# A change to a kernel

A Trainium2 kernel in raw Bass. Each change is traced through the code before it is run; then its result is given, and at the end why.

## The inputs

From the reference program:

~~~python
D_MODEL = 1024
BATCH = 1
SEQ = 512
DEPTH = 1
MEM_LEN = 256
EPS = 1e-6
NEG_INF = -1e30
BIG = 1e30
NSA_HEADS = 16
NSA_GROUPS = 4
NSA_HPG = NSA_HEADS // NSA_GROUPS
NSA_DH = 64
NSA_SCALE = NSA_DH ** -0.5
CMP_BLOCK = 32
CMP_STRIDE = 16
CMP_HIDDEN = 128
SEL_BLOCK = 64
SEL_TOPK = 16
N_LOCAL_FORCED = 2
WINDOW = 512
SEL_QBLOCK = 32
WIN_QBLOCK = 128
ML_HEADS = 4
ML_DH = 128
ML_CHUNK = 64
CONV_WIDTH = 4
MEM_HEADS = 4
MEM_DH = 128
MEM_SCALE = MEM_DH ** -0.5
D_FF = -(-8 * D_MODEL // (3 * 256)) * 256
N_BRANCH = 3
NSA_Q = NSA_HEADS * NSA_DH
NSA_KV = NSA_GROUPS * NSA_DH
ML_W = ML_HEADS * ML_DH
MEM_W = MEM_HEADS * MEM_DH
IN_SPLITS = (NSA_Q, 6 * NSA_KV, 3 * NSA_HEADS, 3 * ML_W, 2 * ML_HEADS, ML_W, MEM_W, N_BRANCH * D_MODEL)
IN_WIDTH = NSA_Q + 6 * NSA_KV + 3 * NSA_HEADS + 3 * ML_W + 2 * ML_HEADS + ML_W + MEM_W + N_BRANCH * D_MODEL
DEPTH_2 = 2
N_MIXERS = 2
POOL_WINDOWS = (2, 4, 8, 16)
N_POOL_GROUPS = len(POOL_WINDOWS)
CONV_KERNEL = 31
LN_EPS = 1e-5
def setup_inputs(seed=0):
    out = dict(first_inputs(seed))
    for name, value in second_inputs(seed + 1).items():
        if name != "x":
            out[name + "_2"] = value
    return out
def setup_inputs(seed=0):
    import zlib
    import numpy as np
    out = dict(_drawn_inputs(seed))
    spreads = {}
    factors = {'cmp_pe_k': 64.0,
     'ml_conv_b': 16.502,
     'g_mem': 4.814,
     'pool_b_2': 5.307,
     'conv_b_pw1_2': 8.0,
     'conv_b_dw_2': 4.986,
     'conv_ln_g_2': 3.067,
     'conv_ln_b_2': 8.0,
     'conv_b_pw2_2': 5.831,
     'cmp_w1_k': 3.752,
     'cmp_w2_k': 3.827,
     'cmp_pe_v': 8.0,
     'ml_head_g': 7.723}
    for name, (base, spread) in spreads.items():
        noise = np.random.default_rng([zlib.crc32(name.encode()), seed]).standard_normal(out[name].shape)
        drawn = base * np.exp(spread * noise) if base else spread * noise
        out[name] = __import__('jax').numpy.asarray(drawn.astype(out[name].dtype))
    for name, factor in factors.items():
        out[name] = (out[name] * factor).astype(out[name].dtype)
    return out
~~~

## The kernel

This version passes the check below. Parts that the changes do not touch are left out, as marked.

~~~python
from contextlib import ExitStack
import numpy as np
import concourse.bass as bass
from concourse import mybir
F32 = mybir.dt.float32
F32R = mybir.dt.float32r
ALU = mybir.AluOpType
ACT = mybir.ActivationFunctionType
AX_X = mybir.AxisListType.X
P = 128
T = 512
D = 1024
KT = D // P
TT = T // P
MEM = 256
MT = MEM // P
UC = 256
UNIT = KT * UC
# ... lines 19 to 22 left out
GROUPS, HPG, DH = 4, 4, 64
NC = (T - 32) // 16 + 1
NCP = NC + 1
# ... lines 26 to 29 left out
POOL_PAD = 8
NEG = -1e30
C_KV, C_GATE, C_QK, C_V, C_IF, C_O, C_QMEM, C_MERGE = 1024, 2560, 2608, 3632, 4144, 4152, 4664, 5176
# ... lines 33 to 38 left out
    ROW[_name] = NROWS
    NROWS += _count
# ... lines 41 to 52 stand in the diff
SCHEDULE = [("unit", u) for u in range(6)]
for _h in range(4):
    SCHEDULE += [("mem_scores", _h), ("unit", 6 + 2 * _h), ("mem_turn", _h), ("unit", 7 + 2 * _h), ("mem_out", _h)]
# ... lines 56 to 65 stand in the diff
PER_FFN = 2 * UP_STEPS + 12
U_FFN = [0] * 5
# ... lines 68 to 76 left out
STEPS = [(br, qb, hh) for br in range(2) for qb in range(TT) for hh in range(HPG)]
NS = len(STEPS)
S_BANK = (2, 3)
OUT_BANK = (7, 1)
# ... lines 81 to 89 stand in the diff
for _u in range(N_UNITS):
    _s = 2 if _u in FIRST_UP else (_u + _flip) % 2
    NEED.append(max(_last.get(_s, -1) + 1, _u - 2 if _s == 2 else 0))
    SLOT.append(_s)
# ... lines 94 to 111 left out
        self.sem, self.n, self.made = sem, 0, 0
# ... lines 113 to 120 left out
        self.base, self.per, self.made = self.n, per, 0
# ... lines 122 to 132 left out
    for qb in range(TT):
# ... lines 134 to 145 left out
def layout(inputs):
    arrays = dict(inputs)
    w_in = np.asarray(arrays["w_in"])[0]
    gates = np.zeros((D, 2 * P), w_in.dtype)
# ... lines 150 to 158 left out
def build(nc, A, const_in, invcount_in, out):
    with ExitStack() as ctx:
        def sem(name):
            return ctx.enter_context(nc.semaphore(name))
        base = (nc.sbuf_base + 63) // 64 * 64
        limit = nc.sbuf_usable_end
        def at(name, shape, off, dt=F32):
            n = 4
            for s in shape[1:]:
                n *= s
            assert off + n <= limit, (name, off, n, limit)
            return nc.alloc_sbuf_tensor_at(name, shape, dt, offset=off)
        KB = 1024
# ... lines 172 to 178 left out
        raw = [at(f"w_raw{s}", [P, UNIT], W0 + 8 * KB * s) for s in range(2)]
        AR = W0 + 48 * KB
        w_hi = [at(f"w_hi{s}", [P, UNIT], off, F32R) for s, off in enumerate((W0 + 16 * KB, W0 + 24 * KB, AR + 32 * KB))]
        w_lo = [at(f"w_lo{s}", [P, UNIT], off, F32R) for s, off in enumerate((W0 + 32 * KB, W0 + 40 * KB, AR + 116 * KB + 64))]
# ... lines 183 to 196 left out
        v_sw = [at("v_sel", [P, TT, UC], PE0), at("v_win", [P, TT, UC], PE0 + 4 * KB)]
        gate = at("nsa_gate", [P, TT, 48], PE0 + 8 * KB)
# ... lines 199 to 201 left out
        WK = PE0 + 14 * KB + 32
# ... lines 203 to 213 left out
        KM = WK + 17 * KB
        k_mem = at("k_mem", [P, 4, MEM], KM)
        v_mem = at("v_mem", [P, MT, T], KM + 4 * KB)
        q_mem = at("q_mem", [P, 4, T], KM + 8 * KB)
# ... lines 218 to 225 left out
        k_stage = [[at("k_sel_high", [P, 2, T], WK + 33 * KB, F32R), at("k_sel_low", [P, 2, T], WK, F32R)],
                   [at("k_win_high", [P, 2, T], WK + 37 * KB, F32R), at("k_win_low", [P, 2, T], WK + 4 * KB, F32R)]]
        qk_in = at("qk_in", [P, 8, T + 3], WK)
# ... lines 229 to 255 left out
        kc_st = [at(f"k_cmp_{part}", [P, NCP], WK + 38 * KB + 128 * i, F32R) for i, part in enumerate(("high", "low"))]
# ... lines 257 to 260 left out
        cg_c = nst[:, 48:64]
        nmax = nst[:, 64:96]
# ... lines 263 to 268 stand in the diff
        ma = [at(f"merge_acc{t}", [P, T], WK + (36 + 2 * t) * KB) for t in range(2)]
        X = at("x", [P, KT, T], AR)
        x_tok2 = at("x_tok_again", [P, TT, D], AR + 16 * KB)
# ... lines 272 to 290 left out
        fg = at("final_gain", [P, D], AR + 16 * KB)
        junk3 = at("final_junk", [P, T], AR + 36 * KB)
# ... lines 293 to 299 stand in the diff
        x_in_place = sem("x_in_place")
        rows_in_place = sem("rows_in_place")
        w_landed = [sem("w_landed0"), sem("w_landed1")]
        w_hi_ready = sem("w_hi_ready")
        w_lo_ready = sem("w_lo_ready")
        w_used = sem("w_used")
# ... lines 306 to 317 left out
        evac_act = sem("evac_act")
# ... lines 319 to 337 left out
        ml_const = sem("ml_const")
# ... lines 339 to 362 left out
        kd_landed = sem("k_group_landed")
        q_high = sem("q_first_high_ready")
        q_split = sem("q_split_ready")
        c_s = sem("c_scores_ready")
# ... lines 367 to 380 left out
        s_or = sem("attn_out_read")
        y_done = sem("y_group_done")
# ... lines 383 to 388 stand in the diff
        mg_gate = sem("merge_gate_ready")
        mg_used = sem("merge_gate_used")
# ... lines 391 to 437 left out
        w_in_t = tiles_of(w_in)
# ... lines 439 to 447 left out
        NEXT = [("post", ("norm_g_2", 0)), ("half", None), ("half", ("norm_g_2", 3)), ("half", None), ("last", None)]
# ... lines 449 to 454 left out
        def _(sp):
            def load(u2, s, src, k, n):
                if not isinstance(u2, int) or u2 > 0:
                    sp.wait_ge(w_landed[s], 16)
                    sp.wait_ge(w_lo_ready, u2 * 2 + (s - 1))
                sp.dma_start(raw[s][:, 0:k * n].rearrange("p (k c) -> p k c", c=n), src).then_inc(w_landed[s], 16)
            sp.dma_start(cid[:, :], const_in[:, 0:256]).then_inc(const_in_place, 16)
            for m in range(MT):
                sp.dma_start(mem_tok[:, m, :], A["mem"][0][m * P:(m + 1) * P, :]).then_inc(mem_in_place, 16)
            for t in range(TT):
                sp.dma_start(x_tok[:, t, :], x_rows[:, t, :]).then_inc(x_in_place, 16)
            for u, (w, c, n, kind) in enumerate(UNITS):
                load(u // 2, u % 2, src_fixed[w][:, :, c:c + n], KT, n)
                if u == 4:
                    sp.wait_ge(tok_turned, 16)
                    for b, name in enumerate(("cmp_w1_k", "cmp_w1_v")):
                        for half in range(2):
                            sp.dma_start(cmp_w1[b][DH * half:DH * (half + 1), :, :],
                                         A[name][0][16 * half:16 * half + 16].rearrange("l d h -> d l h")).then_inc(w1_landed, 16)
                if u == 12:
                    sp.wait_ge(evac_act, 10)
                    sp.wait_ge(evac_dve, DVE_EVACS[10])
                    for b in range(2):
                        for i in range(2):
                            sp.dma_start(k_scratch[b, i].rearrange("(t p) n -> p t n", p=P), k_stage[b][i][:, :, :].bitcast(F32)
# ... lines 480 to 497 stand in the diff
                for s in range(2):
                    sp.wait_ge(gt_stored[s], 16 + 16 * GATE_TILES * GROUPS // 2)
                if isinstance(c, int):
                    sp.wait_ge(y_done, GROUPS)
# ... lines 502 to 508 stand in the diff
                merge_loads(c)
            for n in range(4):
                load((U_WOUT + n) // 2, n % 2, wout_t[:, :, n * UC:(n + 1) * UC], KT, UC)
                if n == 1:
                    sp.wait_ge(w_used, U_WOUT)
                    sp.dma_start(x_tok2[:, :, :], x_rows).then_inc(x_again, 16)
            for f in range(5):
# ... lines 516 to 525 left out
                if f == 1:
                    for n in range(2):
                        load((U_POOL + n) // 2, n, pool_t[:, 4 * n:4 * n + 4, :], 4, UC)
                    sp.wait_ge(w_used, U_POOL)
# ... lines 530 to 537 left out
            sp.wait_ge(w_used, N_UNITS)
            sp.dma_start(fg[:, :], A["final_g_2"].rearrange("(o d) -> o d", o=1).to_broadcast([P, D])).then_inc(fg_landed, 16)
            for t in range(TT):
                sp.wait_ge(fin_y, t + 1)
                sp.dma_start(out[0].rearrange("(t p) d -> p t d", p=P)[:, t, :], o_tok[:, t, :]).then_inc(stored, 16)
            sp.wait_ge(stored, 16 * TT)
# ... lines 544 to 553 stand in the diff
                if NEED[u] > 0:
                    act.wait_ge(w_used, NEED[u])
                nc.scalar.activation(w_hi[SLOT[u]][:, 0:n], raw[s][:, 0:n], ACT.Copy).then_inc(w_hi_ready, 1)
# ... lines 557 to 559 left out
            def root_of_sum(n):
                act.wait_ge(sumsq, n)
                nc.scalar.activation(rb[:, :], bank[SUM_BANK][:, :], ACT.Sqrt, bias=eps, scale=1.0 / D).then_inc(root, 1)
# ... lines 563 to 568 left out
            def hi_part(src, j, gain=1.0):
                nc.scalar.activation(h_hi[:, j, :], src, ACT.Copy, scale=gain).then_inc(h_hi_s, 1)
# ... lines 571 to 597 left out
            def load_small():
# ... lines 599 to 602 left out
                for half in range(2):
                    act.dma_start(gate_b[32 * half:32 * half + 4, half:half + 1],
                                  A["ml_gate_b"][0][4 * half:4 * half + 4].rearrange("(a b) -> a b", b=1)).then_inc(ml_const, 16)
            def evacuate(u):
                w, c, n, kind = UNITS[u]
                b0, b1 = bank[2 * (u % 2)], bank[2 * (u % 2) + 1]
                act.wait_ge(w_used, u + 1)
                v0 = b0[:, :].rearrange("p (t c) -> p t c", c=UC)
                v1 = b1[:, :].rearrange("p (t c) -> p t c", c=UC)
                cp = ACT.Copy
# ... lines 613 to 616 left out
                elif kind == "q_mem":
                    ins = nc.scalar.activation(q_mem[:, 2 * (u - 4), :], b0[:, :], cp)
                elif kind in ("kc", "vc"):
                    for g in range(2):
                        rows_ = b0[DH * g:DH * (g + 1), :]
# ... lines 622 to 630 stand in the diff
                    act.wait_ge(ml_const, 32)
                    for i in range(2):
                        ins = nc.scalar.activation(if_row[i][:, :], b0[32 * i:32 * i + 4, :], ACT.Identity,
# ... lines 634 to 651 stand in the diff
                act.wait_ge(mem_m, h + 1)
# ... lines 653 to 657 left out
            def mem_turn(h):
                act.wait_ge(mem_t, h + 1)
                nc.scalar.activation(pt_mem[:, 0, :], bank[6][:, :], ACT.Copy).then_inc(mem_ta, 1)
            def mem_out(h):
                act.wait_ge(mem_o, h + 1)
                nc.scalar.activation(ymem[0][:, h, :], bank[4][:, :], ACT.Copy).then_inc(mem_yh, 1)
            def cmp_hidden(b):
                act.wait_ge(cmp_h, b + 1)
                nc.scalar.activation(hid_c[:, :, :], bank[5][:, 0:4 * NC].rearrange("p (g n) -> p g n", n=NC), ACT.Silu).then_inc(cmp_hs, 1)
# ... lines 667 to 672 left out
            def ml_rows(_):
# ... lines 674 to 676 left out
            def ml_cols(_):
                act.wait_ge(g_turned, 1)
                nc.scalar.activation(emt, bank[7][:, 16:32], ACT.Exp, scale=-1.0).then_inc(emt_ready, 1)
            def ml_scores(h):
# ... lines 681 to 685 left out
            def ml_out(h):
# ... lines 687 to 695 left out
            def ml_norm(half):
# ... lines 697 to 700 left out
            def ml_turn(_):
# ... lines 702 to 718 left out
            for s in range(2):
                act.sem_inc(gt_stored[s], 16)
            with act.Fori(0, GROUPS) as g:
                high_in_loop(g * 2 + U_NSA // 2, 1, 1)
                act.wait_ge(w_used, g * 4 + (U_NSA + 1))
# ... lines 724 to 729 stand in the diff
                    act.wait_ge(s_m, g * NS + (i + 1))
                    nc.scalar.activation(prob[i % 4][:, 0:n], prob[i % 4][:, 0:n], ACT.Exp, bias=nmax[:, i:i + 1], scale=-1.0,
                                         accum_out=psum_row[:, i:i + 1]).then_inc(s_e, 1)
                def turn_step(i):
                    if i % 2 == 0:
                        br, qb, hh = STEPS[i]
                        n = P * (qb + 1)
# ... lines 737 to 751 stand in the diff
                    if i == 3:
                        act.wait_ge(c_sh, g + 1)
# ... lines 754 to 774 stand in the diff
                for b in range(3):
                    nc.scalar.activation(mg[b][:, :, :], mg[b][:, :, :], ACT.Sigmoid).then_inc(mg_gate, 1)
                high_in_loop(c + (U_MERGE // 2 + 1), 0, 0)
            merge(0)
            with act.Fori(1, 4) as c:
                merge(c)
            for n in range(4):
# ... lines 782 to 784 left out
                if n >= 2:
                    for q in range(4):
                        j = 4 * (n - 2) + q
                        act.wait_ge(x_turned, j + 1)
                        nc.scalar.activation(X[:, j, :], bank[TURN_BANK[q]][:, :], ACT.Copy).then_inc(x_kept, 1)
                act.wait_ge(w_used, U_WOUT + n + 1)
# ... lines 791 to 797 left out
            for f in range(5):
                event = R_EVENT[f] if f < 4 else 9
                slot = SLOT[U_FFN[f] + 2]
# ... lines 801 to 849 left out
                if f == 3:
# ... lines 851 to 890 left out
                    act.wait_ge(w_used, U_PW2 + 4)
# ... lines 892 to 900 left out
            act.wait_ge(fin_sum, 1)
# ... lines 902 to 910 stand in the diff
                nc.gpsimd.tensor_tensor(w_lo[d][:, :], raw[u % 2][:, :], w_hi[d][:, :].bitcast(F32), ALU.subtract).then_inc(w_lo_ready, 1)
            for u in range(NFIX + 1):
# ... lines 913 to 919 stand in the diff
            pool.wait_ge(inv_landed, 16)
            for j in range(KT):
                c0 = POOL_PAD - (1 << (j // 2))
# ... lines 923 to 927 left out
            pool.wait_ge(w_lo_ready, U_PW1 + 1)
# ... lines 929 to 931 left out
        def _(pe):
# ... lines 933 to 947 left out
            def pair_products(slots, x, banks, ready):
                for k in range(KT):
                    ready(k)
                    for s, b in zip(slots, banks):
                        for t in range(2):
                            c = k * UC + t * P
                            wh, wl = w_hi[s][:, c:c + P], w_lo[s][:, c:c + P]
                            out_ = bank[b + t][:, :]
# ... lines 956 to 960 left out
            def token_products(s, cols, x, tiles, b0):
                for t in range(tiles):
                    out_ = bank[b0 + t // 2][:, UC * (t % 2):UC * (t % 2) + cols]
# ... lines 964 to 999 left out
            def unit(u):
                w, c, n, kind = UNITS[u]
                s, b0 = u % 2, 2 * (u % 2)
# ... lines 1003 to 1041 left out
            def cmp_hidden(b):
# ... lines 1043 to 1049 left out
                for r in range(16):
                    ins = nc.tensor.matmul(bank[5][:, 0:4 * NC].rearrange("p (g n) -> p g n", n=NC), cmp_w1[b][:, r, :],
# ... lines 1052 to 1058 stand in the diff
                ins.then_inc(gate_turned, 1)
            def cmp_out(b):
# ... lines 1061 to 1071 left out
            def ml_cols(_):
# ... lines 1073 to 1079 left out
            def ml_scores(h):
                if h == 0:
# ... lines 1082 to 1085 left out
                    pe.wait_ge(ml_const, 64)
# ... lines 1087 to 1089 left out
                for sb in range(TT):
                    n = TT * h + sb
                    if n >= 2:
                        pe.wait_ge(s_masked, n - 1)
                    nc.tensor.matmul(bank[5 + n % 2][:, 0:T - P * sb], qk_in[:, 4 + h, 3 + P * sb:3 + P * (sb + 1)],
# ... lines 1095 to 1101 stand in the diff
                    for sb in range(tb + 1):
                        c = (P + 1) * (tb % 2)
# ... lines 1104 to 1106 left out
            def ml_turn(_):
                pe.wait_ge(evac_act, NFIX)
# ... lines 1109 to 1113 left out
            steps = {"unit": unit, "mem_scores": mem_scores, "mem_turn": mem_turn, "mem_out": mem_out, "cmp_hidden": cmp_hidden,
                     "cmp_out": cmp_out, "gate_turn": gate_turn, "ml_cols": ml_cols, "ml_scores": ml_scores, "ml_out": ml_out,
                     "ml_turn": ml_turn}
            for what, n in SCHEDULE:
                if what in steps:
                    steps[what](n)
# ... lines 1120 to 1138 stand in the diff
                        m, first = made[0] // (3 * KT), made[0] % (3 * KT)
                        last = min(3 * KT, first + count)
                        gate_products(m, first, last)
                        made[0] += last - first
                        count -= last - first
                pe.wait_ge(w_lo_ready, g * 4 + (U_NSA + 1))
                pe.wait_ge(gt_copied, g * GATE_TILES + 2)
# ... lines 1146 to 1151 stand in the diff
                    return nc.tensor.matmul(out_, q, keys[1], start=False, stop=True)
# ... lines 1153 to 1162 stand in the diff
                    if i >= len(S_BANK):
                        pe.wait_ge(s_m, g * NS + (i + 1 - len(S_BANK)))
                    stacked(bank[S_BANK[i % len(S_BANK)]][:, 0:n], hh, qb, [k_st[br][0][:, 0:n], k_st[br][1][:, 0:n]]).then_inc(s_s, 1)
                def turn(i):
                    br, qb, hh = STEPS[i]
# ... lines 1168 to 1173 left out
                def weigh(i):
                    br, qb, hh = STEPS[i]
                    pe.wait_ge(s_pa if i % 2 == 0 else s_pd, g * (NS // 2) + (i // 2 + 1))
                    if i % HPG == 0 and i >= 2 * HPG:
                        pe.wait_ge(s_or, g * (NS // HPG) + (i // HPG - 1))
# ... lines 1179 to 1183 left out
                for i in range(NS + 3):
                    if i < NS:
                        scores(i)
                    if 2 <= i < NS + 2:
# ... lines 1188 to 1200 stand in the diff
                        c = 256 * (qb % 2) + DH * hh
# ... lines 1202 to 1208 stand in the diff
                        ins = nc.tensor.transpose(bank[6 + t][:, qb * P:(qb + 1) * P], y_tok[:, qb, t * P:(t + 1) * P], ident)
                    ins.then_inc(y_turned, 1)
                gates(GATE_TILES * 3 * KT)
            def merge(c):
                for s in range(2):
                    pe.wait_ge(w_lo_ready, c * 2 + (U_MERGE + 1 + s))
                    if not isinstance(c, int):
                        pe.wait_ge(mg_used, c * 6 - (4 if s == 0 else 0))
                    elif s == 1:
                        pe.wait_ge(gt_copied, GATE_TILES * GROUPS + 2)
                    if s == 0:
                        if isinstance(c, int):
                            pe.wait_ge(gt_copied, GATE_TILES * GROUPS + 2)
# ... lines 1222 to 1374 left out
        def _(dve):
# ... lines 1376 to 1405 left out
            def unit(u):
                w, c, n, kind = UNITS[u]
                if kind in ACT_ONLY:
                    return
# ... lines 1410 to 1419 stand in the diff
                elif kind == "q_mem":
                    ins = v.tensor_copy(q_mem[:, 2 * (u - 4) + 1, :], b1[:, :])
                elif kind in ("kc", "vc"):
                    for g in range(2):
                        rows_ = b1[DH * g:DH * (g + 1), :]
# ... lines 1425 to 1447 stand in the diff
                        link(v.tensor_scalar(acc, qk_in[:, j, 0:T], col("ml_conv_w", j, 0), col("ml_conv_b", j), ALU.mult, ALU.add))
                        for k in range(1, 4):
                            ins = v.scalar_tensor_tensor(acc, qk_in[:, j, k:k + T], col("ml_conv_w", j, k), acc, ALU.mult, ALU.add)
# ... lines 1451 to 1466 left out
            def mem_out(h):
                dve.wait_ge(mem_yh, h + 1)
                v.tensor_tensor(ymem[1][:, h, :], bank[4][:, :], ymem[0][:, h, :].bitcast(F32), ALU.subtract).then_inc(mem_y, 1)
            def cmp_place(b):
                dve.wait_ge(evac_act, 7 + b)
# ... lines 1472 to 1474 left out
            def cmp_out(b):
                dve.wait_ge(cmp_o, b + 1)
                if b == 0:
                    ins = v.tensor_copy(kcmp[:, :, :].rearrange("p g n -> p (g n)"), bank[6][:, 0:4 * NC])
                else:
                    ins = v.tensor_copy(vcmp[0:NC, :, :].rearrange("p g d -> p (g d)"), bank[6][0:NC, 0:GROUPS * DH])
# ... lines 1481 to 1487 stand in the diff
                link(v.scalar_tensor_tensor(row4[1][:, :], if_row[1][:, :], 0.0, row4[2][:, :], ALU.min, ALU.subtract))
                link(v.tensor_tensor_scan(row4[3][:, :], ones4[:, :], row4[1][:, :], 0.0, ALU.mult, ALU.add))
                link(v.tensor_tensor(row4[0][:, :], if_row[0][:, :], row4[3][:, :], ALU.subtract))
# ... lines 1491 to 1493 left out
            def ml_cols(_):
                dve.wait_ge(emt_ready, 1)
                mark(v.tensor_copy(g_col, bank[7][:, 0:16]), g_cols, 1)
            def ml_scores(h):
# ... lines 1498 to 1517 left out
            def ml_out(h):
# ... lines 1519 to 1523 left out
                link(v.scalar_tensor_tensor(den, den2, -1.0, den2, ALU.mult, ALU.max))
# ... lines 1525 to 1531 stand in the diff
                rr = rr_ml.rearrange("p (t h) -> p t h", h=4)[:, :, 2 * half:2 * half + 2]
                dve.wait_ge(m_root, half + 1)
                link(v.reciprocal(rr, rr))
                for h in (2 * half, 2 * half + 1):
# ... lines 1536 to 1539 left out
            def ml_turn(_):
# ... lines 1541 to 1556 left out
            with dve.Fori(0, GROUPS) as g:
                chain.enter(g, 0, NSA_PER)
                dve.wait_ge(w_used, g * 4 + (U_NSA + 1))
                kc = kcmp[:, bass.ds(g, 1), :].rearrange("p a n -> p (a n)")
# ... lines 1561 to 1565 left out
                for h in range(HPG):
                    if h < 2:
                        dve.wait_ge(q_high, g * 2 + (h + 1))
                    ins = v.tensor_tensor(q_st[halves[1 - h % 2], h, :], bank[h // 2][halves[h % 2], :],
                                          q_st[halves[h % 2], h, :].bitcast(F32), ALU.subtract)
                    if h < HPG - 1:
                        link(ins)
                ins.then_inc(q_split, 1)
# ... lines 1574 to 1580 stand in the diff
                def cmp_shift():
                    v.tensor_tensor(pc3, pc3, cmax.unsqueeze(2).to_broadcast([P, 16, NC]), ALU.subtract).then_inc(c_sh, 1)
# ... lines 1583 to 1594 left out
                def mask_step(i):
                    br, qb, hh = STEPS[i]
# ... lines 1597 to 1603 left out
                def turn_step(i):
                    if i % 2 == 1:
                        br, qb, hh = STEPS[i]
# ... lines 1607 to 1609 left out
                def out_step(k):
                    br, qb, _ = STEPS[HPG * k]
# ... lines 1612 to 1648 left out
            def merge(c):
# ... lines 1650 to 1727 left out
            for f in range(5):
                slot = SLOT[U_FFN[f] + 2]
                def up(i, first=False):
# ... lines 1731 to 1744 left out
                    for t in range(2):
                        mark(v.tensor_tensor(tg[t][:, :], tg[t][:, :], bank[b + 2 + t][:, :], ALU.mult), up_read, n + (t + 1))
                        hh = hid[0][:, bass.ds(i * 2 + t, 1), :].rearrange("p a n -> p (a n)")
# ... lines 1748 to 1759 left out
                kind, gain = NEXT[f]
# ... lines 1761 to 1912 left out
~~~

## The check

Each version is built for the chip and then run in the instruction-level simulator with its race detector on. The run must end, and the outputs must be finite and agree with the reference within bounds. A version can fail by a data race, a semaphore race, a deadlock, NaN or inf, wrong values, a read of memory that it has not written, or a refusal by the build. The simulator fills memory that was never written with NaN and refuses most reads of bytes that still belong to an earlier tile. The race detector takes semaphore waits and drains, with what follows from them, as order. Queue order serves between TensorE's matmuls and transposes, except in the row-tile case below; on another engine it does not order a compute instruction's write after an earlier compute instruction's read, whatever the distance. It also counts as data races, when nothing orders them, two engines on one PSUM bank and 32-partition quadrant, reads included; two matmuls from different row tiles of one tiling mode into one bank and quadrant; and two Pool instructions in which different Q7 cores both read or both write the same 16 partitions, the cores being counted from each operand's start partition. A wait on an engine's compute instruction covers its earlier compute instructions. Most reads of SBUF or PSUM bytes last written under another tensor's name are refused, padding included.

## Change 1, to the kernel above

~~~diff
--- before.py
+++ after.py
@@ -41,12 +41,18 @@
 UNITS = [("mem", 0, UC, "mem_k"), ("mem", 256, UC, "mem_k"), ("mem", 512, UC, "mem_v"), ("mem", 768, UC, "mem_v"),
          ("in", C_QMEM, UC, "q_mem"), ("in", C_QMEM + UC, UC, "q_mem"),
          ("in", C_KV, UC, "kc"), ("in", C_KV + 256, UC, "vc"), ("in", C_KV + 512, UC, "ks"), ("in", C_KV + 1024, UC, "kw"),
-         ("in", C_KV + 768, UC, "vs"), ("in", C_KV + 1280, UC, "vw"), ("gates", 0, P, "gate"), ("gates", P, P, "if"),
-         ("in", C_QK, UC, "qk"), ("in", C_QK + 256, UC, "qk"), ("in", C_QK + 512, UC, "qk"), ("in", C_QK + 768, UC, "qk"),
-         ("in", C_V, UC, "v"), ("in", C_V + UC, UC, "v"), ("in", C_O, UC, "o"), ("in", C_O + UC, UC, "o")]
+         ("in", C_KV + 768, UC, "vs"), ("gates", 0, P, "gate"), ("in", C_KV + 1280, UC, "vw"), ("gates", P, P, "if"),
+         ("in", C_QK, UC, "qk"), ("in", C_QK + 256, UC, "qk"), ("in", C_QK + 512, UC, "qk"), ("in", C_MERGE + 2 * D, UC, "merge"),
+         ("in", C_QK + 768, UC, "qk"), ("in", C_V, UC, "v"), ("in", C_MERGE + 2 * D + UC, UC, "merge"), ("in", C_V + UC, UC, "v"),
+         ("in", C_MERGE + 2 * D + 2 * UC, UC, "merge"), ("in", C_O, UC, "o"), ("in", C_MERGE + 2 * D + 3 * UC, UC, "merge"),
+         ("in", C_O + UC, UC, "o")]
 NFIX = len(UNITS)
-FEATURE_MAJOR = ("mem_k", "q_mem", "kc", "vc", "ks", "kw", "qk")
-ACT_ONLY = ("mem_v", "gate", "if", "o")
+FEATURE_MAJOR = ("mem_k", "q_mem", "kc", "vc", "ks", "kw", "qk", "merge")
+ACT_ONLY = ("mem_v", "gate", "if", "o", "merge")
+UNIT_OF, TURN_OF = {}, []
+for _u, (_, _, _, _kind) in enumerate(UNITS):
+    TURN_OF.append(len(UNIT_OF.setdefault(_kind, [])))
+    UNIT_OF[_kind].append(_u)
 DVE_EVACS = [0]
 for _u in UNITS:
     DVE_EVACS.append(DVE_EVACS[-1] + (_u[3] not in ACT_ONLY))
@@ -56,10 +62,10 @@
     if _h in (1, 2):
         SCHEDULE += [("cmp_place", _h - 1)]
 SCHEDULE += [("gate_turn", 0), ("cmp_hidden", 0), ("cmp_out", 0), ("unit", 14), ("cmp_hidden", 1), ("cmp_out", 1),
-             ("ml_const", 0), ("ml_rows", 0), ("unit", 15), ("unit", 16), ("unit", 17), ("ml_cols", 0), ("unit", 18),
-             ("ml_scores", 0), ("ml_out", 0), ("unit", 19), ("ml_scores", 1), ("ml_out", 1),
-             ("unit", 20), ("ml_gain", 0), ("ml_norm", 0), ("unit", 21), ("ml_scores", 2), ("ml_out", 2), ("ml_scores", 3),
-             ("ml_gain", 1), ("ml_out", 3), ("ml_norm", 1), ("ml_turn", 0)]
+             ("ml_const", 0), ("ml_rows", 0), ("unit", 15), ("unit", 16), ("unit", 17), ("unit", 18), ("ml_cols", 0),
+             ("unit", 19), ("ml_scores", 0), ("unit", 20), ("ml_out", 0), ("unit", 21), ("ml_scores", 1), ("unit", 22), ("ml_out", 1),
+             ("unit", 23), ("ml_gain", 0), ("ml_norm", 0), ("ml_scores", 2), ("unit", 24), ("ml_out", 2),
+             ("unit", 25), ("ml_scores", 3), ("ml_gain", 1), ("ml_out", 3), ("ml_norm", 1), ("ml_turn", 0)]
 U_NSA = NFIX
 U_MERGE = U_NSA + 4 * GROUPS
 U_WOUT = U_MERGE + 2 * 4
@@ -81,9 +87,11 @@
 CMP_BANK = (2, 3, 5, 6)
 CMP_OUT_BANK = (3, 5)
 GATE_BANK = (4, 0)
-GATE_TILES = 6
-GATE_PRE, GATE_STEP = 18, 3
-GATE_EVAC = {8: 0, 16: 1, 24: 2, 32: 3}
+GATE_TILES, ALL_TILES = 4, 6
+GATE_PRE, GATE_CMP, GATE_TAIL = 24, 1, (8, 5)
+GATE_STEP = [2 if qb == 0 else 1 for br, qb, hh in STEPS] + [1] * 3
+GATE_EVAC = {6: 1, 25: 2}
+HALF = KT * P
 FIRST_UP = tuple(_u + 1 for _u in U_FFN)
 SLOT, NEED, WIDTH = [], [], []
 _flip, _last = 0, {}
@@ -263,6 +271,7 @@
         psum_row = nst[:, 96:128]
         prec = nst[:, 128:160]
         cg = nst[:, 160:192]
+        gt_front = at("gate_stage_front", [P, 2, T], WK + 33 * KB)
         gt_stage = [at(f"gate_stage{i}", [P, T], WK + (40 + 2 * i) * KB) for i in range(2)]
         ym = [at("merged_hi", [P, 8, T], WK, F32R), at("merged_lo", [P, 8, T], WK + 16 * KB, F32R)]
         mg = [at(f"merge_gate{b}", [P, 2, T], PE0 + 4 * KB * b) for b in range(3)]
@@ -293,7 +302,7 @@
         o_tok = at("out_tok", [P, TT, D], AR + 20 * KB)
         bank = [ctx.enter_context(nc.psum_tensor(f"bank{i}", [P, T], F32)) for i in range(8)]
         k_scratch = nc.dram_tensor("k_scratch", [2, 2, 2 * P, T], F32, kind="Internal").ap()
-        g_scratch = nc.dram_tensor("gate_scratch", [GATE_TILES * GROUPS, P, T], F32, kind="Internal").ap()
+        g_scratch = nc.dram_tensor("gate_scratch", [ALL_TILES * GROUPS, P, T], F32, kind="Internal").ap()
         const_in_place = sem("const_in_place")
         mask_in_place = sem("mask_in_place")
         mem_in_place = sem("mem_in_place")
@@ -383,6 +392,7 @@
         y_turned = sem("y_group_turned")
         y_split = sem("y_group_split")
         gt_half = sem("gate_unit_half_made")
+        gt_front_stored = sem("gate_front_stored")
         gt_copied = sem("gate_tile_copied")
         gt_stored = [sem("gate_tile_stored0"), sem("gate_tile_stored1")]
         mg_landed = sem("merge_gates_landed")
@@ -480,18 +490,19 @@
                                          ).then_inc(k_stored, 16)
             sp.wait_ge(k_stored, 64)
             with sp.Fori(0, GROUPS) as g:
-                def gate_load(b):
-                    load(g * 2 + (U_NSA // 2 + (b + 1) // 2), (b + 1) % 2, w_in_t[:, :, bass.ds(g * UC + (C_MERGE + b * D), UC)], KT, UC)
+                def half_gate_load(t):
+                    load(g * 2 + (U_NSA // 2 + 1), t, w_in_t[:, :, bass.ds(g * UC + (C_MERGE + D + t * P), P)], KT, P)
                 load(g * 2 + U_NSA // 2, 0, w_in_t[:, :, bass.ds(g * UC, UC)], KT, UC)
-                gate_load(0)
-                gate_load(1)
+                load(g * 2 + U_NSA // 2, 1, w_in_t[:, :, bass.ds(g * UC + C_MERGE, UC)], KT, UC)
+                half_gate_load(0)
+                sp.wait_ge(gt_front_stored, 16 * GROUPS)
                 sp.wait_ge(y_split, g * 2 + 2)
                 for b in range(2):
                     for i in range(2):
                         for half in range(2):
                             sp.dma_start(k_st[b][i][DH * half:DH * (half + 1), :].bitcast(F32),
                                          k_scratch[b, i, bass.ds(g * DH, DH), :]).then_inc(kd_landed, 16)
-                gate_load(2)
+                half_gate_load(1)
             def merge_loads(c):
                 for s in range(2):
                     load(c + U_MERGE // 2, s, proj_t[s][:, :, bass.ds(c * UC, UC)], KT, UC)
@@ -502,7 +513,7 @@
                 else:
                     sp.wait_ge(mg_used, c * 6)
                 for b in range(3):
-                    sp.dma_start(mg[b][:, :, :], g_scratch[bass.ds(c * GATE_TILES + 2 * b, 2), :, :].rearrange("t p n -> p t n")
+                    sp.dma_start(mg[b][:, :, :], g_scratch[bass.ds(c * ALL_TILES + 2 * b, 2), :, :].rearrange("t p n -> p t n")
                                  ).then_inc(mg_landed, 16)
             merge_loads(0)
             with sp.Fori(1, 4) as c:
@@ -544,10 +555,10 @@
         @block.scalar
         def _(act):
             chain = Chain(act_chain_s)
-            def high_in_loop(u2, s, slot):
+            def high_in_loop(u2, s, slot, n=UNIT):
                 act.wait_ge(w_landed[s], u2 * 16 + 16)
                 act.wait_ge(w_used, u2 * 2 + (s - 1))
-                nc.scalar.activation(w_hi[slot][:, :], raw[s][:, :], ACT.Copy).then_inc(w_hi_ready, 1)
+                nc.scalar.activation(w_hi[slot][:, 0:n], raw[s][:, 0:n], ACT.Copy).then_inc(w_hi_ready, 1)
             def high(u):
                 s, n = u % 2, WIDTH[u]
                 act.wait_ge(w_landed[s], 16 * (u // 2 + 1))
@@ -622,9 +633,9 @@
                         nc.scalar.activation(kv_c[u - 6][0:DH, g, :], rows_, cp)
                         ins = nc.scalar.activation(kv_c[u - 6][DH:P, g, 0:T - 16], rows_[:, 16:T], cp)
                 elif kind in ("ks", "kw"):
-                    ins = nc.scalar.activation(k_stage[u - 8][0][:, 0, :], b0[:, :], cp)
+                    ins = nc.scalar.activation(k_stage[kind == "kw"][0][:, 0, :], b0[:, :], cp)
                 elif kind in ("vs", "vw"):
-                    ins = nc.scalar.activation(v_sw[u - 10][:, 0:2, :], v0, cp)
+                    ins = nc.scalar.activation(v_sw[kind == "vw"][:, 0:2, :], v0, cp)
                 elif kind == "gate":
                     ins = nc.scalar.activation(gate_T[:, :], b0[0:48, :], ACT.Sigmoid)
                 elif kind == "if":
@@ -634,18 +645,28 @@
                                                    bias=gate_b[32 * i:32 * i + 4, i:i + 1])
                 elif kind == "qk":
                     act.wait_ge(k_stored, 64)
-                    ins = nc.scalar.activation(qk_in[:, 2 * (u - 14), 3:3 + T], b0[:, :], cp)
+                    ins = nc.scalar.activation(qk_in[:, 2 * TURN_OF[u], 3:3 + T], b0[:, :], cp)
                 elif kind == "v":
-                    h0 = 2 * (u - 18)
+                    h0 = 2 * TURN_OF[u]
                     for t in range(2):
                         ins = nc.scalar.activation(v_ml[:, t, h0:h0 + 2, 0:P], v0[:, t, :].rearrange("p (h d) -> p h d", d=P), cp)
+                elif kind == "merge":
+                    if TURN_OF[u] > 0:
+                        act.wait_ge(gt_front_stored, 16 * TURN_OF[u])
+                    nc.scalar.activation(gt_front[:, 0, :], b0[:, :], cp)
+                    ins = nc.scalar.activation(gt_front[:, 1, :], b1[:, :], cp)
                 else:
-                    c0 = UC * (u - 20)
+                    c0 = UC * TURN_OF[u]
                     nc.scalar.activation(o_ml[:, 0:2, c0:c0 + UC], v0, ACT.Sigmoid)
                     ins = nc.scalar.activation(o_ml[:, 2:4, c0:c0 + UC], v1, ACT.Sigmoid)
                 ins.then_inc(evac_act, 1)
+                if kind == "merge":
+                    act.wait_ge(evac_act, u + 1)
+                    g = TURN_OF[u]
+                    act.dma_start(g_scratch[g * ALL_TILES + 4:g * ALL_TILES + 6, :, :].rearrange("t p n -> p t n"), gt_front[:, :, :]
+                                  ).then_inc(gt_front_stored, 16)
                 if kind == "qk":
-                    for j in range(2 * (u - 14), 2 * (u - 14) + 2):
+                    for j in range(2 * TURN_OF[u], 2 * TURN_OF[u] + 2):
                         act.wait_ge(conv_done, j + 1)
                         nc.scalar.activation(qk_in[:, j, 3:3 + T], conv_acc[j % 2][:, :], ACT.Silu).then_inc(qk_ready, 1)
             def mem_scores(h):
@@ -724,6 +745,7 @@
                 for h in range(2):
                     half = slice(DH * h, DH * (h + 1))
                     nc.scalar.activation(q_st[half, h, :], bank[0][half, :], ACT.Copy).then_inc(q_high, 1)
+                high_in_loop(g * 2 + (U_NSA // 2 + 1), 0, 0, HALF)
                 def exp_step(i):
                     br, qb, hh = STEPS[i]
                     n = P * (qb + 1)
@@ -737,15 +759,16 @@
                         act.wait_ge(s_t, g * NS + (i + 1))
                         nc.scalar.activation(probT[i % 4][:, 0:n], bank[5 + i % 2][:, 0:n], ACT.Copy).then_inc(s_pa, 1)
                 def gate_evac(m):
-                    if m % 2 == 0:
-                        act.wait_ge(gt_half, g * 3 + (m // 2 + 1))
+                    if m == 0:
+                        act.wait_ge(gt_half, g + 1)
                     else:
-                        act.wait_ge(w_used, g * 4 + (U_NSA + m // 2 + 2))
-                    act.wait_ge(gt_stored[m % 2], g * 48 + 16 * (m // 2 + 1))
+                        act.wait_ge(w_used, g * 4 + (U_NSA + m + 1))
+                    act.wait_ge(gt_stored[m % 2], g * 32 + 16 * (m // 2 + 1))
                     nc.scalar.activation(gt_stage[m % 2][:, :], bank[GATE_BANK[m % 2]][:, :], ACT.Copy).then_inc(gt_copied, 1)
                     act.wait_ge(gt_copied, g * GATE_TILES + (m + 3))
-                    act.dma_start(g_scratch[bass.ds(g * GATE_TILES + m, 1), :, :].rearrange("a p n -> p (a n)"),
+                    act.dma_start(g_scratch[bass.ds(g * ALL_TILES + m, 1), :, :].rearrange("a p n -> p (a n)"),
                                   gt_stage[m % 2][:, :]).then_inc(gt_stored[m % 2], 16)
+                gate_evac(0)
                 for i in range(NS + 2):
                     if i < NS:
                         exp_step(i)
@@ -754,21 +777,18 @@
                         nc.scalar.activation(p_c[:, :, :, :], p_c[:, :, :, :], ACT.Exp, scale=DH ** -0.5).then_inc(c_e, 1)
                     if i >= 2:
                         turn_step(i - 2)
-                    if i == 2:
-                        high_in_loop(g * 2 + (U_NSA // 2 + 1), 0, 0)
                     if i in GATE_EVAC:
                         gate_evac(GATE_EVAC[i])
                         if GATE_EVAC[i] == 1:
-                            high_in_loop(g * 2 + (U_NSA // 2 + 1), 1, 1)
-                        if GATE_EVAC[i] == 3:
+                            high_in_loop(g * 2 + (U_NSA // 2 + 1), 1, 1, HALF)
+                        if GATE_EVAC[i] == 2:
                             high_in_loop(g * 2 + (U_NSA // 2 + 2), 0, 0)
                 act.wait_ge(c_t, g + 1)
                 for qb in range(TT):
                     ins = nc.scalar.activation(pT_c[:, HPG * qb:HPG * (qb + 1), :],
                                                bank[CMP_BANK[qb]][0:NC, :].rearrange("p (h q) -> p h q", q=P), ACT.Copy)
                 ins.then_inc(c_ta, 1)
-                gate_evac(4)
-                gate_evac(5)
+                gate_evac(3)
             def merge(c):
                 high_in_loop(c + U_MERGE // 2, 1, 1)
                 act.wait_ge(mg_landed, c * 48 + 48)
@@ -902,9 +922,9 @@
             nc.scalar.activation(stat[:, 44:48], stat[:, 40:44], ACT.Sqrt, bias=eps, scale=1.0 / D).then_inc(fin_root, 1)
         @block.gpsimd
         def _(pool):
-            def low_in_loop(u, s):
+            def low_in_loop(u, s, n=UNIT):
                 pool.wait_ge(w_hi_ready, u + 1)
-                nc.gpsimd.tensor_tensor(w_lo[s][:, :], raw[s][:, :], w_hi[s][:, :].bitcast(F32), ALU.subtract).then_inc(w_lo_ready, 1)
+                nc.gpsimd.tensor_tensor(w_lo[s][:, 0:n], raw[s][:, 0:n], w_hi[s][:, 0:n].bitcast(F32), ALU.subtract).then_inc(w_lo_ready, 1)
             def low(u):
                 d = SLOT[u]
                 pool.wait_ge(w_hi_ready, u + 1)
@@ -913,7 +933,7 @@
                 low(u)
             with pool.Fori(0, GROUPS) as g:
                 for n in range(4):
-                    low_in_loop(g * 4 + (U_NSA + 1 + n), (n + 1) % 2)
+                    low_in_loop(g * 4 + (U_NSA + 1 + n), (n + 1) % 2, HALF if n in (1, 2) else UNIT)
             with pool.Fori(0, 4) as i:
                 low_in_loop(i * 2 + (U_MERGE + 1), 1)
                 low_in_loop(i * 2 + (U_MERGE + 2), 0)
@@ -1052,7 +1072,7 @@
                                            src[:, :, 0:NC, r], start=r == 0, stop=r == 15)
                 ins.then_inc(cmp_h, 1)
             def gate_turn(_):
-                pe.wait_ge(evac_act, 13)
+                pe.wait_ge(evac_act, UNIT_OF["gate"][0] + 1)
                 pe.wait_ge(mem_ta, 4)
                 for t in range(TT):
                     ins = nc.tensor.transpose(bank[6][:, 48 * t:48 * (t + 1)], gate_T[:, t * P:(t + 1) * P], cid[0:48, 0:48])
@@ -1095,7 +1115,7 @@
                                      qk_in[:, h, 3 + P * sb:3 + T], start=True, stop=True).then_inc(sT_ready, 1)
             def ml_out(h):
                 pe.wait_ge(s_masked, TT * (h + 1))
-                u = 19 if h < 2 else 20
+                u = UNIT_OF["v"][h // 2] + 1
                 pe.wait_ge(evac_act, u)
                 pe.wait_ge(evac_dve, DVE_EVACS[u])
                 for tb in range(TT):
@@ -1120,19 +1140,19 @@
             pe.wait_ge(m_lo_s, 4)
             with pe.Fori(0, GROUPS) as g:
                 def gate_products(m, first, last):
-                    b, t = m // 2, m % 2
-                    s, out_ = (b + 1) % 2, bank[GATE_BANK[t]][:, :]
+                    s, out_ = (1, 1, 0, 1)[m], bank[GATE_BANK[m % 2]][:, :]
+                    cols, c0 = (UC, m * P) if m < 2 else (P, 0)
                     if first == 0:
                         pe.wait_ge(gt_copied, g * GATE_TILES + (m + 1))
-                        if t == 0:
-                            pe.wait_ge(w_lo_ready, g * 4 + (U_NSA + 2 + b))
+                        if m != 1:
+                            pe.wait_ge(w_lo_ready, g * 4 + (U_NSA + max(m, 1) + 1))
                     for n in range(first, last):
                         k, part = n // 3, n % 3
-                        c = k * UC + t * P
+                        c = k * cols + c0
                         ins = nc.tensor.matmul(out_, (w_lo if part == 2 else w_hi)[s][:, c:c + P],
                                                (h_lo if part == 1 else h_hi)[:, k, :], start=n == 0, stop=n == 3 * KT - 1)
                     if last == 3 * KT:
-                        ins.then_inc(gt_half if t == 0 else w_used, 1)
+                        ins.then_inc(gt_half if m == 0 else w_used, 1)
                 made = [0]
                 def gates(count):
                     while count > 0 and made[0] < GATE_TILES * 3 * KT:
@@ -1146,6 +1166,7 @@
                 products(0, KT, UC, (h_hi, h_lo), (0, 1))
                 gates(GATE_PRE)
                 pe.wait_ge(q_split, g + 1)
+                pe.wait_ge(y_split, g * 2 + 2)
                 def stacked(out_, hh, qb, keys):
                     q = q_st[:, hh, qb * P:(qb + 1) * P]
                     nc.tensor.matmul(out_, q, keys[0], start=True, stop=False)
@@ -1153,10 +1174,11 @@
                 for qb in range(TT):
                     for hh in range(HPG):
                         c = NCP * (2 * qb + hh // 2)
-                        ins = stacked(bank[hh % 2][:, c:c + NCP], hh, qb, [kc_st[0][:, :], kc_st[1][:, :]])
-                ins.then_inc(c_s, 1)
+                        ins = stacked(bank[OUT_BANK[hh % 2]][:, c:c + NCP], hh, qb, [kc_st[0][:, :], kc_st[1][:, :]])
+                        if hh == HPG - 1 and qb == TT - 1:
+                            ins.then_inc(c_s, 1)
+                        gates(GATE_CMP)
                 pe.wait_ge(kd_landed, g * 128 + 128)
-                pe.wait_ge(y_split, g * 2 + 2)
                 def scores(i):
                     br, qb, hh = STEPS[i]
                     n = P * (qb + 1)
@@ -1188,13 +1210,13 @@
                         turn(i - 2)
                     if i >= 3:
                         weigh(i - 3)
-                    gates(GATE_STEP)
+                    gates(GATE_STEP[i])
                 pe.wait_ge(c_p, g + 1)
                 for qb in range(TT):
                     for hh in range(HPG):
                         ins = nc.tensor.transpose(bank[CMP_BANK[qb]][0:NC, hh * P:(hh + 1) * P], p_c[:, qb, hh, :], ident)
                 ins.then_inc(c_t, 1)
-                gates(12)
+                gates(GATE_TAIL[0])
                 pe.wait_ge(c_ta, g + 1)
                 for qb in range(TT):
                     for hh in range(HPG):
@@ -1202,7 +1224,7 @@
                         ins = nc.tensor.matmul(bank[CMP_OUT_BANK[qb // 2]][:, c:c + DH], pT_c[:, HPG * qb + hh, :],
                                                vcmp[0:NC, bass.ds(g, 1), :].rearrange("p a d -> p (a d)"), start=True, stop=True)
                 ins.then_inc(c_o, 1)
-                gates(12)
+                gates(GATE_TAIL[1])
                 pe.wait_ge(y_done, g + 1)
                 for t in range(2):
                     for qb in range(TT):
@@ -1410,10 +1432,10 @@
                 b1 = bank[2 * (u % 2) + 1]
                 v1 = b1[:, :].rearrange("p (t c) -> p t c", c=UC)
                 dve.wait_ge(w_used, u + 1)
-                if u == 14:
+                if u == UNIT_OF["qk"][0]:
                     dve.wait_ge(k_stored, 64)
                     link(v.memset(qk_in[:, :, 0:3], 0.0))
-                if u == 18:
+                if u == UNIT_OF["v"][0]:
                     link(v.memset(v_ml[:, :, :, P:P + 1], 1.0))
                 if kind == "mem_k":
                     ins = v.tensor_copy(k_mem[:, 2 * u + 1, :], b1[:, 0:MEM])
@@ -1425,23 +1447,23 @@
                         link(v.tensor_copy(kv_c[u - 6][0:DH, 2 + g, :], rows_))
                         ins = v.tensor_copy(kv_c[u - 6][DH:P, 2 + g, 0:T - 16], rows_[:, 16:T])
                 elif kind in ("ks", "kw"):
-                    hi_, lo_ = k_stage[u - 8]
+                    hi_, lo_ = k_stage[kind == "kw"]
                     link(v.tensor_scalar(hi_[:, 1, :], b1[:, :], 1.0, None, ALU.mult))
                     v.tensor_tensor(lo_[:, 1, :], b1[:, :], hi_[:, 1, :].bitcast(F32), ALU.subtract)
                     dve.wait_ge(evac_act, u + 1)
                     ins = v.tensor_tensor(lo_[:, 0, :], bank[2 * (u % 2)][:, :], hi_[:, 0, :].bitcast(F32), ALU.subtract)
                 elif kind in ("vs", "vw"):
-                    ins = v.tensor_copy(v_sw[u - 10][:, 2:4, :], v1)
+                    ins = v.tensor_copy(v_sw[kind == "vw"][:, 2:4, :], v1)
                 elif kind == "qk":
-                    ins = v.tensor_copy(qk_in[:, 2 * (u - 14) + 1, 3:3 + T], b1[:, :])
+                    ins = v.tensor_copy(qk_in[:, 2 * TURN_OF[u] + 1, 3:3 + T], b1[:, :])
                 else:
-                    h0 = 2 * (u - 18)
+                    h0 = 2 * TURN_OF[u]
                     link(v.tensor_copy(v_ml[:, 2, h0:h0 + 2, 0:P], v1[:, 0, :].rearrange("p (h d) -> p h d", d=P)))
                     ins = v.tensor_copy(v_ml[:, 3, h0:h0 + 2, 0:P], v1[:, 1, :].rearrange("p (h d) -> p h d", d=P))
                 mark(ins, evac_dve, DVE_EVACS[u + 1])
                 if kind == "qk":
                     dve.wait_ge(evac_act, u + 1)
-                    for j in range(2 * (u - 14), 2 * (u - 14) + 2):
+                    for j in range(2 * TURN_OF[u], 2 * TURN_OF[u] + 2):
                         acc = conv_acc[j % 2][:, :]
                         if j >= 2:
                             dve.wait_ge(qk_ready, j - 1)
@@ -1481,7 +1503,7 @@
                 ins.then_inc(cmp_e, 1)
             def ml_rows(_):
                 link(v.memset(ones4[:, :], 1.0))
-                dve.wait_ge(evac_act, 14)
+                dve.wait_ge(evac_act, UNIT_OF["if"][0] + 1)
                 link(v.tensor_scalar(row4[2][:, :], if_row[1][:, :], -1.0, None, ALU.mult))
                 v.tensor_tensor(row4[2][:, :], if_row[1][:, :], row4[2][:, :], ALU.min).then_inc(f_min, 1)
                 dve.wait_ge(f_log, 1)
@@ -1525,7 +1547,7 @@
                 link(v.tensor_tensor(den, den, emt[:, h:16:4], ALU.max))
                 mark(v.reciprocal(den, den), m_rec, h + 1)
             def ml_gain(half):
-                dve.wait_ge(evac_act, 21 + half)
+                dve.wait_ge(evac_act, UNIT_OF["o"][half] + 1)
                 c = slice(2 * P * half, 2 * P * (half + 1))
                 link(v.tensor_tensor(o_ml[:, :, c], o_ml[:, :, c], head_g[:, c].unsqueeze(1).to_broadcast([P, TT, 2 * P]), ALU.mult))
             def ml_norm(half):
@@ -1574,7 +1596,7 @@
                 dve.wait_ge(c_s, g + 1)
                 for half in range(2):
                     link(v.tensor_tensor(p_c[:, :, half:HPG:2, :],
-                                         bank[half][:, 0:8 * NCP].rearrange("p (q h n) -> p q h n", h=2, n=NCP)[:, :, :, 0:NC],
+                                         bank[OUT_BANK[half]][:, 0:8 * NCP].rearrange("p (q h n) -> p q h n", h=2, n=NCP)[:, :, :, 0:NC],
                                          cneg.rearrange("p (q n) -> p q n", n=NC).unsqueeze(2).to_broadcast([P, TT, 2, NC]), ALU.add))
                 def cmp_max():
                     link(v.reduce_max(cmax, pc3, AX_X))
~~~

### Trace

1. The hunks in order.
- `UNITS`: 22 entries become 26. The gate unit is now 11 and `vw` is 12. Four "merge" units stand at 17, 20, 22 and 24, and `UNIT_OF` and `TURN_OF` are added.
- `SCHEDULE`: units 14 to 25 are interleaved with the ml steps.
- Gate constants: `GATE_TILES` 4, `ALL_TILES` 6, and new pacing lists.
- `gt_front`: SBUF, WK+33 to 37 KB. `g_scratch` keeps 24 tiles. `gt_front_stored` is a new semaphore.
- SP: half-width gate loads, a wait on `gt_front_stored`, and index stride `ALL_TILES`.
- ACT: width argument, a "merge" evacuation with a store, `gate_evac` counts, and moved `high_in_loop` calls.
- Pool: `HALF` widths for n = 1, 2.
- PE: `gate_products` slots, compressed scores in banks 7 and 1 instead of 0 and 1, an earlier `y_split` wait, and interleaved gates.
- DVE: literals become lookups, and compressed scores are read from `OUT_BANK`.

2. Unit indices. The qk units are 14, 15, 16, 18, so `TURN_OF` gives 0 to 3 and `2 * TURN_OF[u]` covers the eight rows. The v units are 19, 21 and the o units 23, 25. `ml_out` waits 20 for h < 2 and 22 after, which covers units 19 and 21. `ml_gain` waits 24 and 26. `ml_rows` waits 14, the gate turn 12. SP's literal `u == 12` waits for `evac_act` 10, and ks and kw are still 8 and 9. `cmp_place` waits 7+b, and kc and vc are still 6 and 7. NFIX = 26 is even, so raw and weight slot parity hold, with `U_NSA // 2` = 13. All literals in print close.

3. Schedule. Is a step placed ahead of what it needs? The first loop runs units 6 to 13, so gate is evacuated in head 2 and turned after head 3. `ml_scores(0)` comes after unit 18 and the last Silu. `ml_out(0)` follows unit 19, `ml_out(2)` follows 21, `ml_gain(1)` follows 25. Scores and out still alternate by head. Each dependency in print points backwards in the schedule.

4. The merge units. `act.wait_ge(w_used, u + 1)` precedes both copies. "merge" is in `ACT_ONLY`, so DVE returns and `DVE_EVACS` does not advance. It is in `FEATURE_MAJOR`, the form in which both banks hold [P, T]. The store waits `evac_act` u+1, covering both copies.
Is `gt_front` overwritten while its DMA reads? Turns 1, 2, 3 wait 16, 32, 48, and only that many increments have been issued, so each wait is exact.
Does `gt_front` hit `k_sel_high`, which starts at the same WK+33 KB? ACT waited `k_stored` 64 at unit 14, before unit 17, so the scratch store has read it. Both rows are written before the DMA reads, so no old name is read. qk_in ends at 16480 bytes, and q_mem ends at KM+16 KB = WK+33 KB. Other tiles possibly at WK+33 to 37 KB are in lines left out, 218-225 and 229-255 among them; no finding can rest on them.

5. DRAM tiles. Merge unit g takes columns C_MERGE+2D+256g and stores g*6+4 and g*6+5. The loop stores g*6+m for m = 0 to 3: tiles 0, 1 from branch 0 and 2, 3 from C_MERGE+D+tP+256g. The merge reads c*6+2b, two tiles, so branch and half match. SP waited `gt_front_stored` 64 in the loop, and waits `gt_stored[s]` for 16+16*16//2 = 144. Each gets 16 at first and 2*16 in each of four groups, 144. No tile can be read before it lands.

6. Weight slots in the loop, g = 0. Unit 26 is in slot 0, 27 in slot 1, half 28 in slot 0, half 29 in slot 1.
- Load of 28: u2 = 14, s = 0 waits `w_lo_ready` 27, the low part of 26 read from raw[0]. High of 28 waits `w_used` 27.
- Load of 29 waits `w_lo_ready` 28. High of 29 waits `w_used` 28, met when tile 1 finishes.
- Unit 30 is the next group's q: load waits 29, high waits `w_used` 29, tile 2's increment.
For g = 3 the last high has u2 = 21 = `U_MERGE // 2`, which `merge_loads(0)` loads. Pool makes 27 whole, 28 and 29 `HALF`, 30 whole, the order of ACT's highs. PE reads slots (1,1,0,1) with row pitch 256 for m < 2 and 128 after, matching the load's `(k c)` form. The low waits are U_NSA+2, +3 and +4.

7. Pacing. 24 before, 16 in the compressed scores, then 8 steps of 2, 24 of 1, 3 of 1 = 43, then 8 and 5: total 96 = 4*24. Tile 0 ends at `GATE_PRE`. Tile 1 has 16 products, gets 8 in steps 0 to 3, and ends at step 3. Tile 2 runs from step 4 to 72 products at step 23. Tile 3 starts at 24 and ends in the tail.
ACT evacuates tile 1 at i=6, tile 2 at i=25, tile 3 after `c_ta`. `w_used` waits are U_NSA+2, +3, +4, each the increment of that tile. `gt_half` is g+1, one per group.

8. Deadlock? `gate_evac(0)` precedes `exp_step(0)` and waits for tile 0, which needs low 27. High 27 is at the head of ACT's body. High 28, also before it, waits for a load that SP issues after only `w_lo_ready` 27, before its `y_split` wait. At step 4 PE waits `gt_copied` 3, given by `gate_evac(0)`. At step 24 it waits 4 from i=6, and low 30 in count (unit 29), whose load SP issues after the k loads. PE's step 3 needs `weigh(0)`, given by ACT's i=2, before i=6. The tail: PE's last 5 products follow `c_ta`, which ACT raises before `gate_evac(3)`. At the next group, PE's wait of g*4+2 on `gt_copied` is that evacuation. No cycle.
`gt_stored` waits: 16, 16, 32, 32, then 48 for g=1, equal to 16 plus two stores.

9. PSUM. Tile 1 now writes bank 0 amid the compressed scores. Is q still being read there? `q_split` is DVE's last read of banks 0 and 1, and DVE waited `q_high` for ACT's two. PE waits `q_split` first. Compressed scores left bank 0, so their `start=True` cannot clear tile 1's bits. By the Trainium skill's PSUM page a start clears its whole bank over the quadrants written, and banks 7, 1, 0 and 4 are distinct.
Bank 7 held the previous y transposes: the added `pe.wait_ge(y_split, g * 2 + 2)` covers their readers. In g=0 ACT and DVE read bank 7 in `ml_cols`; both reads precede `q_split` and `q_high` on their engines.
Does `weigh(0)` overwrite bank 7 while DVE reads the scores? `weigh(0)` waits `s_pa`, after `s_t`, `s_e` and `s_m` of step 0. DVE's two adds stand before the mask steps. A wait on an engine's compute instruction covers its earlier compute instructions, so the read is done. Bank 1 comes later still.
`c_s` sits on the fifteenth-index pair, the last score, and the trailing gate product writes bank 0 only.

10. Reuse of WK+33 to 37 KB after the last front store: SP waits 64 before the `k_st` loads. Tiles written by DVE after `kd_landed` scores inherit that order. `q_st` and `p_c` have no such chain, and their offsets are left out. `gt_stage[0]`, written earlier than before, follows `gt_half`, and PE had waited `m_lo_s` 4 and all ml work.

11. Weighing. Counts, slots, pacing and banks all agree, and no printed line yields a fault. The riskiest new access is the compressed scores in bank 7, closed by the `y_split` wait before and the `s_m` to `s_pa` chain after. What stays open is only whether an unprinted tile shares `gt_front`'s bytes. The forecast is a pass.

Verdict before the run: it passes the check (chance of passing: 82 in 100).

### Result

The version passed the check. It also gave the right result on a Trainium2 chip.

## Why change 1 passed

A near version failed with a data race:

~~~text
RaceCondition: Single-core race (core 0)
WRITE(k_sel_low_twice_122) without proper synchronization with prior op READ(gate_stage_front_139) that updates gate_front_stored to 64, but this WRITE only waited on gate_front_stored >= 48. Both are SDMA packets (numbered per (queue, engine) ring, over the whole run, in the order their producers registered them): prior is packets on HWDGE queue of Activation (qActDynamicHW) engines 0,1,2,3,4,5,6,7,8,9,10,11,12,13,14,15 (#13 on engine 0); current is packets on HWDGE queue of SP (qSPDynamicHW) engines 0,1,2,3,4,5,6,7,8,9,10,11,12,13,14,15 (#46 on engine 0): different DMA queues, and nothing bu [cut]
[cut]
~~~

From that version to this one:

~~~diff
--- before.py
+++ after.py
@@ -496,4 +496,5 @@
                 load(g * 2 + U_NSA // 2, 1, w_in_t[:, :, bass.ds(g * UC + C_MERGE, UC)], KT, UC)
                 half_gate_load(0)
+                sp.wait_ge(gt_front_stored, 16 * GROUPS)
                 sp.wait_ge(y_split, g * 2 + 2)
                 for b in range(2):
@@ -506,6 +507,4 @@
                 for s in range(2):
                     load(c + U_MERGE // 2, s, proj_t[s][:, :, bass.ds(c * UC, UC)], KT, UC)
-                if isinstance(c, int):
-                    sp.wait_ge(gt_front_stored, 16 * GROUPS)
                 for s in range(2):
                     sp.wait_ge(gt_stored[s], 16 + 16 * GATE_TILES * GROUPS // 2)
~~~

The easiest place to break is the reuse of `gt_front`'s bytes. The last front store, `act.dma_start(...)` from `gt_front` with `.then_inc(gt_front_stored, 16)`, runs on ACT's DMA queue. ACT never waits for that fourth store: before its copies it waits at most `16 * TURN_OF[u]` = 48. SP then refills the `k_st` tiles from its own queue. Their offsets are not printed, but the message shows that `k_sel_low_twice`, likely `k_st[0][1]`, overlaps `gate_stage_front`.

The line that keeps this right is `sp.wait_ge(gt_front_stored, 16 * GROUPS)`, a wait for 64, placed before the `k_st` loads. The near version had the same wait only in `merge_loads(0)`, after the whole group loop. That ordered the scratch reads of the merge but not the refill in the first group. Its message says so: the read "updates gate_front_stored to 64, but this WRITE only waited on gate_front_stored >= 48". The 48 likely reached SP through ACT's own wait.

The rule comes from the message and the Trainium skill's DMA page: different queues give no order, and a DMA's source is free once its full increment has arrived. The moved wait still precedes every merge load on SP, so it serves both uses.

The trace in hindsight. The forecast was right. Step 10 decided it: "SP waits 64 before the `k_st` loads" names the line whose move cured the near version; step 4 had rightly found that ACT's own waits end at 48. Step 8 is false in "after only `w_lo_ready` 27": `load` also runs `sp.wait_ge(w_landed[s], 16)`, which is long met, so no cycle follows. The other recounts hold: 24+16+43+13 = 96 products, 144 on `gt_stored`, tile 2 ending at step 23. Step 11 ranked bank 7 as riskiest; the near run failed at the `gt_front` bytes instead. Steps 4 and 11 are false in looking for other sharers only among unprinted tiles: the printed `ma[0]` starts at WK+36 KB and overlaps the last KB of `gt_front`; the pass shows no race there. Steps 4, 10 and 11 left open which unprinted tiles share them. The near message shows that a `k_st` tile does; the pass settles that no sharing there, `q_st` and `p_c` included, is reported as a race.

To carry over. When a new staging tile is stored by DMA from one queue and its bytes are later refilled from another, check that a wait for the last store's full count stands before the first refill, not merely before the stored data is read back.
